# A change to a kernel

A Trainium2 kernel in Tile. Each change is traced through the code before it is run; then its result is given, and at the end why.

## The inputs

From the reference program:

~~~python
D_MODEL = 1024
BATCH = 1
SEQ = 256
DEPTH = 1
N_HEADS = 16
HEAD_DIM = 64
ATTN_WIDTH = N_HEADS * HEAD_DIM
KV_LATENT = 128
IDX_HEADS = 8
IDX_DIM = 64
TOPK_MAX = 256
Q_BLOCK = 128
RNN_WIDTH = 1024
RNN_BLOCKS = 16
RNN_BLOCK_DIM = RNN_WIDTH // RNN_BLOCKS
CONV_WIDTH = 4
LRU_C = 8.0
NORM_EPS = 1e-6
SPLITS = (ATTN_WIDTH, KV_LATENT, IDX_HEADS * IDX_DIM, IDX_DIM, IDX_HEADS, ATTN_WIDTH, RNN_WIDTH, RNN_WIDTH, 2 * D_MODEL)
IN_WIDTH = sum(SPLITS)
ROPE_THETA = 500000.0
MLA_HEADS = 8
MLA_NOPE = 64
MLA_ROPE = 32
MLA_V = 64
KV_LORA = 4 * MLA_V
Q_LORA = 3 * KV_LORA
ATTN_Q_BLOCK = 128
MOBA_HEADS = 8
MOBA_HD = 64
MOBA_ROT = MOBA_HD // 4
MOBA_BLOCK = 256
MOBA_TOPK = 3
MOBA_Q_CHUNK = 32
N_GROUPS = 4
EXPERTS_PER_GROUP = 8
N_EXPERTS = N_GROUPS * EXPERTS_PER_GROUP
EXPERT_TOPK = 2
EXPERT_FF = 256
EXPERT_BLOCK = 256
IN_WIDTH_2 = sum(IN_SPLITS)
_drawn_inputs = setup_inputs
def setup_inputs(seed=0):
    out = dict(first_inputs(seed))
    for name, value in second_inputs(seed + 1).items():
        if name != "x":
            out[name + "_2"] = value
    return out
def setup_inputs(seed=0):
    import zlib
    import numpy as np
    out = dict(_drawn_inputs(seed))
    spreads = {}
    factors = {'b_merge': 8.0,
     'kv_norm_gain': 8.0,
     'idx_ln_bias': 3.736,
     'conv_b': 2.815,
     'b_rg_a': 30.679,
     'b_rg_x': 8.0,
     'attn_norm_2': 7.525,
     'q_norm_2': 8.0,
     'kv_norm_2': 6.637,
     'b_router_group_2': 64.0,
     'final_norm_2': 21.599,
     'ffn_norm_2': 8.0,
     'b_router_expert_2': 21.76}
    for name, (base, spread) in spreads.items():
        noise = np.random.default_rng([zlib.crc32(name.encode()), seed]).standard_normal(out[name].shape)
        drawn = base * np.exp(spread * noise) if base else spread * noise
        out[name] = jnp.asarray(drawn.astype(out[name].dtype))
    for name, factor in factors.items():
        out[name] = (out[name] * factor).astype(out[name].dtype)
    return out
~~~

## The kernel

This version passes the check below. Parts that the changes do not touch are left out, as marked.

~~~python
from contextlib import ExitStack
import numpy as np
import concourse.bass as bass
import concourse.tile as tile
from concourse import mybir
from concourse._compat import with_exitstack
F32 = mybir.dt.float32
F32R = mybir.dt.float32r
I32 = mybir.dt.int32
AF = mybir.ActivationFunctionType
ALU = mybir.AluOpType
AX = mybir.AxisListType
PSUM = bass.MemoryType.PSUM
P = 128
T = 256
D = 1024
EPS = 1e-6
NEG = -1e30
TAKEN = -3e38
SLOT = 32
FILL = -2e38
NBIG, NHL, NMO, NS2, SPARE, POOLDIV = 19, 6, 4, 7, 1, 3
SLOPES = [2.0 ** (-0.5 * (h + 1)) for h in range(16)]
PIECES = [("A", 1600), ("qi0", 2048), ("qi1", 2048), ("xr0", 2048), ("rg", 1024)]
# ... lines 25 to 35 left out
DENSE = [n for n, _ in PIECES]
# ... lines 37 to 41 left out
QUARTERS = [(0, T), (T, T), (2 * T, T), (3 * T, T)]
LAST = [(0, T), (T, T), (2 * T, T), (3 * T, P), (3 * T + P, P)]
COLS = dict(PIECES)
OFFS = {}
# ... lines 46 to 49 left out
WTOTAL = _o
V_NORM, V_BM, V_CW, V_CB, V_BA, V_BX, V_FIN = 0, 8, 24, 56, 64, 72, 80
V_GF, V_GA2, V_QN, V_KN, V_FFN, V_HS = 88, 96, 104, 110, 112, 120
NV = 128
R_KV, R_LG, R_LB, R_RB = 0, 128, 192, 256
NR = 292
C_ID, C_TRI, C_IOTA = 0, 128, 256
NCA = 288
B_CM, B_DIST, B_RA, B_RB = 0, 256, 512, 640
NCB = 704
@with_exitstack
def tile_two_blocks(ctx: ExitStack, tc: tile.TileContext, w, xT_d, vecs_d, rows_d, consa_d, consb_d, wr_d, lam_d, out_d):
    nc = tc.nc
    cst = ctx.enter_context(tc.tile_pool(name="cst", bufs=1))
    s2p = ctx.enter_context(tc.tile_pool(name="s2p", bufs=NS2))
    tiny = ctx.enter_context(tc.tile_pool(name="tiny", bufs=4))
    bigp = ctx.enter_context(tc.tile_pool(name="bigp", bufs=NBIG))
    dense_stack = ExitStack()
    hlp = dense_stack.enter_context(tc.tile_pool(name="hlp", bufs=NHL))
    dn = dense_stack.enter_context(tc.tile_pool(name="dn", bufs=1))
    psum_stack = ExitStack()
    psp = psum_stack.enter_context(tc.tile_pool(name="psp", bufs=2, space=PSUM))
    live = [0]
    def gone(n):
        live[0] -= n
    def big(name, dt=F32, cols=2048):
        live[0] += 1
        return slot(name, dt, cols)
    def slot(name, dt=F32, cols=2048):
        return bigp.tile([P, cols], dt, tag="big", name=name)
    def big3(name, dt=F32, m=8):
        return big(name, dt).rearrange("p (m t) -> p m t", m=m)
    def s2(name, dt=F32, cols=512):
        return s2p.tile([P, cols], dt, tag="s2", name=name)
    def tn(n, name, dt=F32):
        return tiny.tile([P, n], dt, tag=f"tn{n}", name=name)
    def mmp(name):
        return psp.tile([P, 512], F32, tag="mm", name=name, bufs=3)
    def pst(name):
        return psp.tile([P, 512], F32, tag="t", name=name)
    def pso(name="po"):
        return psp.tile([P, 512], F32, tag="o", name=name, bufs=1)
# ... lines 92 to 94 left out
    def load(n, t, c0=0, c1=None):
        c = COLS[n]
        c1 = c1 or c
        nc.sync.dma_start(t[:, c0:c1], w[OFFS[n]:OFFS[n] + P * c].rearrange("(p c) -> p c", p=P)[:, c0:c1])
    mop = [None]
    def alloc(name):
        if (emitted[0] - len(DENSE)) % (NBIG - 1 + NMO) < NBIG - 1 or emitted[0] < len(DENSE):
            return slot(name)
        return mop[0].tile([P, 2048], F32, tag="mo", name=name, bufs=NMO)
    def ensure(upto):
        while emitted[0] <= upto:
            n = order[emitted[0]]
            raw[n] = alloc("w_" + n)
            if n == "dn7_3":
                load(n, raw[n], 0, 1024)
                load(n, raw[n], 1024, 2048)
            else:
                load(n, raw[n])
            emitted[0] += 1
    def piece(name):
        i = order.index(name)
        ensure(min(max(i + 1, i - 1 + NBIG - live[0] - SPARE), len(DENSE) - 1 + NBIG - 1))
        return raw[name]
    xT = big3("xT")
    vecs = cst.tile([P, NV], F32, name="vecs")
    consa = cst.tile([P, NCA], F32, name="consa")
    consb = dn.tile([P, NCB], F32, name="consb")
    rows = cst.tile([P, NR], F32, name="rows")
# ... lines 123 to 130 left out
    iota = consa[:, C_IOTA:C_IOTA + 32]
    cm = consb[:, B_CM:B_CM + T]
    dist = consb[:, B_DIST:B_DIST + T]
    ones = cst.tile([P, P], F32, name="ones")
    nc.vector.memset(ones, 1.0)
    nc.scalar.activation(cst.tile([P, 1], F32, name="warm"), ones[:, 0:1], AF.Exp)
    ropeA = consb[:, B_RA:B_RA + 128].rearrange("p (b c) -> p b c", b=2)
    ropeB = consb[:, B_RB:B_RB + 64].rearrange("p (b c) -> p b c", b=2)
    def vec(base, m):
        return vecs[:, base + m:base + m + 1]
    def rsqrt(v, n, y=None):
        if y is None:
            y = tn(n, "rs_y")
        t = tn(n, "rs_t")
        vh = tn(n, "rs_v")
        nc.vector.tensor_scalar(y.bitcast(I32), v.bitcast(I32), -0.5, float(0x5F3759DF), ALU.mult, ALU.add)
        nc.vector.tensor_scalar(vh, v, -0.5, None, ALU.mult)
        for _ in range(3):
            for i in range(n):
                nc.vector.scalar_tensor_tensor(t[:, i:i + 1], y[:, i:i + 1], vh[:, i:i + 1], y[:, i:i + 1], ALU.mult, ALU.mult)
            nc.vector.scalar_tensor_tensor(y, t, 1.5, y, ALU.add, ALU.mult)
        return y
    todo = []
    def tick(n=1):
        for _ in range(n):
            if todo:
                for f in todo.pop(0):
                    f()
    nsplit = [0]
    def split(view, nk, width, eng=None):
        hl = hlp.tile([P, 1024], F32R, tag="hl", name="hl")
        n = nk * width
        h, l = (hl[:, o:o + n].rearrange("p (k c) -> p k c", k=nk) for o in (0, 512))
        nsplit[0] += 1
        e = eng or (nc.gpsimd if nsplit[0] % POOLDIV == 0 else nc.vector)
        nc.scalar.activation(h, view, AF.Copy)
        e.tensor_tensor(l, view, h.bitcast(F32), ALU.subtract)
        return h, l
    def mm3(out, ah, al, bh, bl, ks, first=True, last=True):
        n = 3 * len(ks)
        i = 0
        for k in ks:
            for l_, r_ in ((ah, bh), (ah, bl)):
                nc.tensor.matmul(out, l_(k), r_(k), start=first and i == 0, stop=last and i == n - 1)
                i += 1
        for k in ks:
            nc.tensor.matmul(out, al(k), bh(k), start=first and i == 0, stop=last and i == n - 1)
            i += 1
    def at(t, off=0):
        return lambda k: t[:, off + k, :]
    def dense_fm(ps, name, rh, rl, nk=8, width=T, c0=0, late=False):
        wv = piece(name)[:, :nk * width].rearrange("p (k c) -> p k c", k=nk)
        def part(j, q):
            c = c0 + j * P
            h, l = split(wv[:, 4 * q:4 * q + 4, c:c + P], 4, P)
            return ps[:, j * T:(j + 1) * T], (lambda k: h[:, k - 4 * q, :]), (lambda k: l[:, k - 4 * q, :]), rh, rl
# ... lines 187 to 214 left out
    def bcast_s(col, tag, name):
        pt = pst("pb")
        dg = s2("dg")
        for b in range(2):
            nc.vector.tensor_scalar(dg[:, b * P:(b + 1) * P], ident, col[:, b:b + 1], None, ALU.mult)
            nc.tensor.matmul(pt[:, b * P:(b + 1) * P], ones, dg[:, b * P:(b + 1) * P], start=True, stop=True)
        t = dn.tile([P, T], F32, tag=tag, name=name)
        nc.vector.tensor_copy(t, pt[:, :T])
        return t
    def token_sums(groups):
        pt = pst("pts")
        for i, sqs in enumerate(groups):
            for b in range(2):
                for n, sq in enumerate(sqs):
                    nc.tensor.matmul(pt[:, 2 * i + b:2 * i + b + 1], sq[:, b * P:(b + 1) * P], ones[:, 0:1], start=n == 0, stop=n == len(sqs) - 1)
        return pt
    def bc2(t, m):
        return t.unsqueeze(1).to_broadcast([P, m, T])
    def v3(t, m=2):
        return t[:, :m * T].rearrange("p (m t) -> p m t", m=m)
    def split_out(dst_h, dst_l, src):
        nc.scalar.activation(dst_h, src, AF.Copy)
        nc.vector.tensor_tensor(dst_l, src, dst_h.bitcast(F32), ALU.subtract)
    BLK = ((0, P), (P, 3 * P))
    def attend(q_of, k_of, mask, scales, v_of, done):
        pr = []
        pT = []
        def logits():
            pss = [psp.tile([P, 512], F32, tag="s", name="ps_s") for _ in range(2)]
# ... lines 244 to 258 left out
        def transposes():
            for hd in range(2):
                pt = pst("pt")
                for i in range(3):
                    nc.tensor.transpose(pt[:, i * P:(i + 1) * P], pr[hd][:, i * P:(i + 1) * P], ident)
                t = s2("pT")
                nc.scalar.activation(t[:, :3 * P], pt[:, :3 * P], AF.Copy)
                pT.append(t)
        def values():
            po = pso()
            for hd in range(2):
                o = po[64 * hd:64 * hd + 64, :]
                nc.tensor.matmul(o[:, 0:T], v_of(hd, 0), pT[hd][:, 0:T], start=True, stop=False)
                nc.tensor.matmul(o[:, P:T], v_of(hd, 1), pT[hd][:, T:3 * P], start=False, stop=True)
            done(po)
        return logits, transposes, values
    def pairs(units):
        st = [[units[0][0]]]
        for m, u in enumerate(units):
            st += [[units[m + 1][0]] if m + 1 < len(units) else [], [u[1]], [u[2]]]
        return [x for x in st if x]
# ... lines 280 to 317 left out
    s_tok = cst.tile([P, 2], F32, name="s_tok")
    w8 = cst.tile([P, 16], F32, name="w8")
    def input_scale():
        pt = token_sums([[sqf[:, 0:T], sqf[:, T:2 * T]]])
        v = tn(2, "v")
        nc.vector.tensor_scalar(v, pt[:, 0:2], 1.0 / D, EPS, ALU.mult, ALU.add)
        rsqrt(v, 2, s_tok)
        gone(1)
        return bcast_s(s_tok, "u1f", "s_bc")
# ... lines 327 to 348 left out
    def ck_transpose():
        ptA = pst("ptA")
        for b in range(2):
            nc.tensor.transpose(ptA[:, b * P:(b + 1) * P], kdup[:, b, :], ident)
        for b in range(2):
            nc.tensor.transpose(ptA[:, T + b * P:T + (b + 1) * P], ctok[:, b, :], ident)
        nc.vector.tensor_copy(kT, ptA[:, 0:T])
        nc.vector.tensor_copy(cT, ptA[:, T:2 * T])
# ... lines 357 to 363 left out
    def index_scores(m):
        pss = [psp.tile([P, 512], F32, tag="s", name="ps_i") for _ in range(2)]
# ... lines 366 to 376 left out
    dm = dn.tile([P, 512], F32, tag="u2", name="dm")
    wk = s2("wk")
    def pick(r):
        for b, (c0, c1) in enumerate(BLK):
            src = sc if r == 0 else wk
            m8 = tn(8, "m8")
            nc.vector.max(m8, src[:, c0:c1])
            nc.vector.match_replace(wk[:, c0:c1], m8, src[:, c0:c1], TAKEN)
        if r == 7:
            nc.vector.tensor_scalar(wk[:, :3 * P], wk[:, :3 * P], -2e30, NEG, ALU.is_gt, ALU.mult)
            nc.vector.tensor_tensor(dm[:, 0:P], wk[:, 0:P], dist[:, P:T], ALU.add)
            nc.vector.tensor_tensor(dm[:, P:3 * P], wk[:, P:3 * P], dist, ALU.add)
    kv = {}
    def head_k(i):
        if i == 0:
            kv["k"] = big3("kTs")
        uu = raw["ukuv"]
        ps = pst("p_uk")
        for j in range(2):
            m = 2 * i + j
            nc.tensor.matmul(ps[:, j * T:(j + 1) * T], uu[:, m * P:(m + 1) * P], cT, start=True, stop=True)
        for j in range(2):
            m = 2 * i + j
            nc.scalar.activation(kv["k"][:, m, :], ps[:, j * T:(j + 1) * T], AF.Copy, scale=vec(V_HS, m))
    def head_v(i):
        if i == 0:
            kv["v"] = big3("vv", m=2)
        uu = raw["ukuv"]
        for b in range(2):
            ps = pst("p_uv")
            nc.tensor.matmul(ps, cT[:, b * P:(b + 1) * P], uu[:, 1024 + 512 * i:1536 + 512 * i], start=True, stop=True)
            nc.scalar.activation(kv["v"][:, b, 512 * i:512 * i + 512], ps, AF.Copy)
        gone(2 * i)
    hb = cst.tile([P, 32], F32, name="hb")
    sp4 = cst.tile([P, 8], F32, name="sp4")
    nsp4 = cst.tile([P, 8], F32, name="nsp4")
    nc.vector.tensor_scalar(hb[:, 0:16], vecs[:, V_BM:V_BM + 16], 0.5, None, ALU.mult)
    nc.vector.tensor_scalar(hb[:, 16:32], vecs[:, V_BA:V_BA + 16], 0.5, None, ALU.mult)
    lam = cst.tile([P, 8], F32, name="lam")
    nc.sync.dma_start(lam, lam_d)
    ab = tn(8, "ab")
    nlam = tn(8, "nlam")
    nc.vector.tensor_scalar(nlam, lam, -1.0, None, ALU.mult)
    nc.vector.tensor_tensor(ab, lam, nlam, ALU.min)
# ... lines 421 to 425 left out
    gfa = cst.tile([P, 8], F32, name="gfa")
    nc.vector.tensor_tensor(gfa, vecs[:, V_GF:V_GF + 8], vecs[:, V_GA2:V_GA2 + 8], ALU.mult)
    live[0] += 2
    wr = cst.tile([P, 8, 36], F32, name="wr")
    nc.sync.dma_start(wr, wr_d)
    nc.gpsimd.tensor_tensor(wr, wr, vecs[:, V_FFN:V_FFN + 8].unsqueeze(2).to_broadcast([P, 8, 36]), ALU.mult)
    rgv = raw["rg"][:, :1024].rearrange("p (m g j) -> p m g j", m=8, g=2)
    la = big3("la")
# ... lines 434 to 438 left out
    def rnn_conv(m):
        xr = xrt[m // 2][:, m % 2, :]
        xc = xcs[m] = s2("xc")
        nc.scalar.activation(xc[:, :T], xr[:, 3:259], AF.Identity, bias=vec(V_CB, m), scale=vec(V_CW, 3 * 8 + m))
        for kk in range(3):
            nc.vector.scalar_tensor_tensor(xc[:, :T], xr[:, kk:kk + T], vec(V_CW, kk * 8 + m), xc[:, :T], ALU.mult, ALU.add)
    def rnn_gate(m):
# ... lines 446 to 452 left out
        for g in range(2):
            nc.scalar.activation(rt[:, g * T:(g + 1) * T], pg[:, g * T:(g + 1) * T], AF.Tanh, bias=hb[:, 16 + 8 * g + m:17 + 8 * g + m], scale=0.5)
        tt = s2("tt")
        nc.scalar.activation(la[:, m, :], rt[:, 0:T], AF.Exp, bias=nsp4[:, m:m + 1], scale=nsp4[:, m:m + 1])
        nc.scalar.activation(tt[:, 0:T], rt[:, 0:T], AF.Tanh, bias=sp4[:, m:m + 1], scale=sp4[:, m:m + 1])
        nc.vector.tensor_scalar(tt[:, T:2 * T], tt[:, 0:T], 1.0, None, ALU.add)
        nc.vector.reciprocal(tt[:, T:2 * T], tt[:, T:2 * T])
# ... lines 460 to 462 left out
    def rnn_scan(m):
        if m == 0:
            nc.scalar.activation(yy, yy, AF.Sqrt, scale=1.0 / 16)
        nc.gpsimd.tensor_tensor(yy3[:, m, :], yy3[:, m, :], ix[:, m, :], ALU.mult)
        nc.vector.tensor_tensor_scan(ix[:, m, :], la[:, m, :], yy3[:, m, :], 0.0, ALU.mult, ALU.add)
        gone(2 * (m // 7))
    def L(f, *a):
        return lambda: f(*a)
    todo += [[ck_transpose], [L(index_scores, 0)], [L(index_scores, 1)], [L(index_scores, 2)], [L(index_scores, 3), L(rnn_conv, 0)]]
    for m in range(8):
        st = [[L(pick, m)], [L(rnn_gate, m)]]
        if m < 7:
            st[0].append(L(rnn_conv, m + 1))
        if m < 4:
            st[1].append(L(head_k, m))
        elif m < 6:
            st[1].append(L(head_v, m - 4))
        todo += st
    for i in range(4):
        ps = mmp("p_xr")
        dense_fm(ps, f"xr{i}", xhk, xlk)
        xr = s2("xr", cols=520).rearrange("p (m t) -> p m t", m=2)
        nc.gpsimd.memset(xr[:, :, 0:3], 0.0)
        nc.vector.tensor_tensor(xr[:, :, 3:259], v3(ps), bc2(s_bc, 2), ALU.mult)
# ... lines 487 to 495 left out
    def attn1(m):
        def done(po):
            if m == 0:
                att["o"] = big3("oT")
            nc.scalar.activation(att["o"][:, m, :], po[:, :T], AF.Copy, scale=0.5)
            gone(3 * (m // 7))
        return attend(lambda hd, b: qT[64 * hd:64 * hd + 64, m, b * P:(b + 1) * P],
                      lambda hd, n: kv["k"][64 * hd:64 * hd + 64, m, 0:n],
                      (dm[:, 0:P], dm[:, P:3 * P]), SLOPES[2 * m:2 * m + 2],
                      lambda hd, b: kv["v"][:, b, 64 * (2 * m + hd):64 * (2 * m + hd) + 64], done)
    st = pairs([attn1(m) for m in range(8)])
    for m in range(8):
        st[m].append(L(rnn_scan, m))
    todo += st
    def merge_gate(nm, base, i, dst):
        ps = mmp("p_" + nm)
        dense_fm(ps, f"{nm}{i}", xhk, xlk)
        g = s2("g")
        nc.vector.tensor_tensor(v3(g), v3(ps), bc2(s_bc, 2), ALU.mult)
        for j in range(2):
            m = 2 * i + j
            nc.scalar.activation(dst[:, m, :], g[:, j * T:(j + 1) * T], AF.Tanh, bias=hb[:, base + m:base + m + 1], scale=0.5)
        tick()
    def gated(nm, i, other, dh, dl):
        ps = mmp("p_" + nm)
        dense_fm(ps, f"{nm}{i}", xhk, xlk)
        sl = slice(2 * i, 2 * i + 2)
        g = s2("g")
        t = s2("gt")
        nc.vector.tensor_tensor(v3(g), v3(ps), bc2(s_bc, 2), ALU.mult)
        nc.scalar.activation(t, g, AF.Tanh, scale=0.5)
        nc.gpsimd.tensor_tensor(v3(g), v3(g), other()[:, sl, :], ALU.mult)
        nc.vector.scalar_tensor_tensor(t, t, 1.0, g, ALU.add, ALU.mult)
        split_out(dh[:, sl, :], dl[:, sl, :], v3(t))
        tick()
# ... lines 531 to 538 left out
    for i in range(4):
        gated("gr", i, lambda: ix, hgh, hgl)
    gone(1)
    merge_gate("ma", 0, 2, tma)
# ... lines 543 to 552 left out
    for i in range(4):
        gated("ga", i, lambda: att["o"], ogh, ogl)
    gone(1)
    merge_gate("ma", 0, 3, tma)
# ... lines 557 to 569 left out
    sq1 = dn.tile([P, 512], F32, tag="u2", name="sq1")
    for i in range(4):
        ps = mmp("p_wo")
        dense_fm(ps, f"wo{i}", at(mixh), at(mixl), late=i == 0)
        for j in range(2):
            m = 2 * i + j
            x1 = xT[:, m, :]
            nc.vector.scalar_tensor_tensor(x1, ps[:, j * T:(j + 1) * T], 0.5, x1, ALU.mult, ALU.add)
            nc.scalar.activation(hh[:, m, :], x1, AF.Copy, scale=gfa[:, m:m + 1])
            nc.vector.scalar_tensor_tensor(hl_[:, m, :], x1, gfa[:, m:m + 1], hh[:, m, :].bitcast(F32), ALU.mult, ALU.subtract)
        for j in range(2):
            m = 2 * i + j
            q = s2("q") if m else sq1
            nc.scalar.activation(q[:, 0:T], xT[:, m, :], AF.Square)
            nc.scalar.activation(q[:, T:2 * T], xT[:, m, :], AF.Square, scale=vec(V_GF, m))
            if m:
                nc.gpsimd.tensor_tensor(sq1, sq1, q[:, :512], ALU.add)
    gone(2)
    s1 = cst.tile([P, 2], F32, name="s1")
    s12 = cst.tile([P, 2], F32, name="s12")
    sbc = {}
    def block2_scale():
        pt = token_sums([[sq1[:, 0:T]], [sq1[:, T:2 * T]]])
        v = tn(2, "v")
        nc.vector.tensor_scalar(v, pt[:, 0:2], 1.0 / D, EPS, ALU.mult, ALU.add)
        rsqrt(v, 2, s1)
        v2 = tn(2, "v2")
        nc.vector.tensor_tensor(v2, s1, s1, ALU.mult)
        nc.vector.scalar_tensor_tensor(v2, v2, 1.0 / D, pt[:, 2:4], ALU.mult, ALU.mult)
        nc.vector.tensor_scalar(v2, v2, EPS, None, ALU.add)
        nc.vector.tensor_tensor(s12, rsqrt(v2, 2), s1, ALU.mult)
    def block2_bcast():
        sbc["12"] = bcast_s(s12, "u1f", "s12_bc")
        sbc["1"] = bcast_s(s1, "u1e", "s1_bc")
# ... lines 604 to 606 left out
    sq2 = dn.tile([P, 2, T], F32, tag="u2", name="sq2")
    for i in range(4):
        ps = mmp("p_cq")
        dense_fm(ps, f"cq{i}" if i < 3 else "ckv", hhk, hlk, late=i == 0)
        if i == 1:
            block2_scale()
        for j in range(2):
            m = 2 * i + j
            g = vec(V_QN, m)
            p_ = ps[:, j * T:(j + 1) * T]
            nc.scalar.activation(cqp[:, m, :], p_, AF.Copy, scale=g)
            nc.vector.scalar_tensor_tensor(cql[:, m, :], p_, g, cqp[:, m, :].bitcast(F32), ALU.mult, ALU.subtract)
        q = s2("q")
        nc.scalar.activation(q[:, :512], ps, AF.Square)
        if i in (0, 3):
            nc.gpsimd.tensor_tensor(sq2[:, i // 3, :], q[:, 0:T], q[:, T:2 * T], ALU.add)
        else:
            for j in range(2):
                nc.gpsimd.tensor_tensor(sq2[:, 0, :], sq2[:, 0, :], q[:, j * T:(j + 1) * T], ALU.add)
# ... lines 626 to 628 left out
    def put_o(which, m, po):
        if m == 0:
            obo[which] = big3("o" + which, F32R)
        split_out(obo[which][:, m, :], obo[which][:, 4 + m, :], po[:, :T])
        gone((3 if which == "a" else 2) * (m // 3))
    def rope_tm(X, H, rot, tab, eng=None):
        eng = eng or nc.vector
        half = rot // 2
        t = s2("rope")[:, :H * rot].rearrange("p (h r) -> p h r", h=H)
        bc = lambda a, n: a.unsqueeze(1).to_broadcast([P, H, n])
        eng.tensor_tensor(t[:, :, 0:half], X[:, :, half:rot], bc(tab[:, rot:rot + half], half), ALU.mult)
        eng.tensor_tensor(t[:, :, half:rot], X[:, :, 0:half], bc(tab[:, rot + half:2 * rot], half), ALU.mult)
        eng.tensor_tensor(X, X, bc(tab[:, 0:rot], rot), ALU.mult)
        eng.tensor_tensor(X, X, t, ALU.add)
    krt = dn.tile([P, 2, 32], F32, name="krt")
    sqk = cst.tile([P, 4], F32, name="sqk")
    ps = mmp("p_kr")
    h, l = split(piece("kr")[:, :256].rearrange("p (k c) -> p k c", k=8), 8, 32)
    mm3(ps[0:32, 0:T], lambda k: h[:, k, :], lambda k: l[:, k, :], hhk, hlk, range(8))
    krf = dn.tile([32, T], F32, tag="u1g", name="krf")
    nc.scalar.activation(krf, ps[0:32, 0:T], AF.Copy)
    def key_rope():
        pt = pst("ptk")
        for b in range(2):
            nc.tensor.transpose(pt[:, 32 * b:32 * b + 32], krf[:, b * P:(b + 1) * P], ident[0:32, 0:32])
        for b in range(2):
            nc.vector.tensor_scalar(krt[:, b, :], pt[:, 32 * b:32 * b + 32], s12[:, b:b + 1], None, ALU.mult)
            rope_tm(krt[:, b, :].unsqueeze(1), 1, 32, ropeA[:, b, :])
    def latent_scales():
        s12q = tn(2, "s12q")
        nc.vector.tensor_tensor(s12q, s12, s12, ALU.mult)
        pt = token_sums([[sq2[:, 0, :]], [sq2[:, 1, :]]])
        vq = tn(4, "vq")
        for i, dim in ((0, 768), (1, 256)):
            nc.vector.scalar_tensor_tensor(vq[:, 2 * i:2 * i + 2], s12q, 1.0 / dim, pt[:, 2 * i:2 * i + 2], ALU.mult, ALU.mult)
        nc.vector.tensor_scalar(vq, vq, EPS, None, ALU.add)
        rq = rsqrt(vq, 4)
        for i in range(2):
            nc.vector.tensor_tensor(sqk[:, 2 * i:2 * i + 2], rq[:, 2 * i:2 * i + 2], s12, ALU.mult)
# ... lines 668 to 670 left out
    for i in range(3):
# ... lines 672 to 678 left out
        for b in range(2):
            nc.scalar.activation(qtm[:, b, i * T:(i + 1) * T], ps[:, b * T:(b + 1) * T], AF.Copy, scale=sqk[:, b:b + 1])
        tick()
    wv = piece("ukv").rearrange("p (k c) -> p k c", k=2)
    for i in range(2):
        hl2 = [split(wv[:, k:k + 1, 512 * i:512 * i + 512], 1, 512) for k in range(2)]
        for b in range(2):
            ps = mmp("p_ukv")
            mm3(ps, lambda k: cqp[:, 6 + k, b * P:(b + 1) * P], lambda k: cql[:, 6 + k, b * P:(b + 1) * P],
                lambda k: hl2[k][0][:, 0, :], lambda k: hl2[k][1][:, 0, :], range(2))
            p4 = ps.rearrange("p (h c) -> p h c", h=4)
            nc.scalar.activation(ktm[:, b, 4 * i:4 * i + 4, 0:64], p4[:, :, 0:64], AF.Copy, scale=sqk[:, 2 + b:3 + b])
            nc.scalar.activation(vm[:, b, 256 * i:256 * i + 256].rearrange("p (h c) -> p h c", h=4), p4[:, :, 64:128], AF.Copy, scale=sqk[:, 2 + b:3 + b])
        tick()
    gone(2)
    def mla_rope(b):
        rope_tm(qtm[:, b, :].rearrange("p (h c) -> p h c", c=96)[:, :, 64:96], 8, 32, ropeA[:, b, :])
        nc.gpsimd.tensor_copy(ktm[:, b, :, 64:96], krt[:, b, :].unsqueeze(1).to_broadcast([P, 8, 32]))
    mla = {}
    def mla_T(i):
        if i == 0:
            mla["q"] = big3("qTm")
            mla["k"] = big3("kTm")
        for src, dst in ((qtm, mla["q"]), (ktm.rearrange("p b h c -> p b (h c)"), mla["k"])):
            pt = pst("ptm")
            for j in range(2):
                for b in range(2):
                    c = (2 * i + j) * 96
                    nc.tensor.transpose(pt[0:96, j * T + b * P:j * T + (b + 1) * P], src[:, b, c:c + 96], ident)
            nc.vector.tensor_copy(dst[0:96, 2 * i:2 * i + 2, :], v3(pt)[0:96])
        gone(2 * (i // 3))
    def attn_mla(m):
        return attend(lambda hd, b: mla["q"][0:96, 2 * m + hd, b * P:(b + 1) * P],
                      lambda hd, n: mla["k"][0:96, 2 * m + hd, 0:n],
                      cmask, [96.0 ** -0.5] * 2,
                      lambda hd, b: vm[:, b, 64 * (2 * m + hd):64 * (2 * m + hd) + 64],
                      lambda po: put_o("a", m, po))
    mla_rope(0)
    mla_rope(1)
    st = pairs([attn_mla(m) for m in range(4)])
    todo += [[L(mla_T, 0)]]
    for m in range(1, 4):
        st[3 * m - 3].append(L(mla_T, m))
    todo += st
    qkt = big3("qkt", m=2)
    vb = big3("vb", m=2)
    for i in range(6):
        ps = mmp("p_qkv")
        dense_tm((ps, ps), f"{'qkv'[i // 2]}b{i % 2}", hh, hl_)
        for b in range(2):
            dst = qkt[:, b, i * T:(i + 1) * T] if i < 4 else vb[:, b, (i - 4) * T:(i - 3) * T]
            nc.scalar.activation(dst, ps[:, b * T:(b + 1) * T], AF.Copy, scale=s12[:, b:b + 1])
        tick()
    tok = {}
    def residual(i, b):
        if i == 0 and b == 0:
            tok["x2"] = big3("x2", m=2)
        if b == 0:
            for j in range(4):
                m = 4 * i + j
                nc.vector.scalar_tensor_tensor(xT[:, m, :], xT[:, m, :], vec(V_GF, m), sbc["1"], ALU.mult, ALU.mult)
        pt = pst("ptx")
        for j in range(4):
            nc.tensor.transpose(pt[:, j * P:(j + 1) * P], xT[:, 4 * i + j, b * P:(b + 1) * P], ident)
        nc.scalar.activation(tok["x2"][:, b, 512 * i:512 * i + 512], pt, AF.Copy)
        gone(i * b)
    def moba_rope(b):
        rope_tm(qkt[:, b, :].rearrange("p (h c) -> p h c", c=64)[:, :, 0:16], 16, 16, ropeB[:, b, :])
    def moba_T(i):
        if i == 0:
            kv["m"] = big3("qkT")
        pt = pst("ptq")
        for j in range(2):
            for b in range(2):
                c = (2 * i + j) * P
                nc.tensor.transpose(pt[:, j * T + b * P:j * T + (b + 1) * P], qkt[:, b, c:c + P], ident)
        nc.vector.tensor_copy(kv["m"][:, 2 * i:2 * i + 2, :], v3(pt))
        gone(i // 3)
    def attn_moba(m):
        return attend(lambda hd, b: kv["m"][64 * hd:64 * hd + 64, m, b * P:(b + 1) * P],
                      lambda hd, n: kv["m"][64 * hd:64 * hd + 64, 4 + m, 0:n],
                      cmask, [64.0 ** -0.5] * 2,
                      lambda hd, b: vb[:, b, 64 * (2 * m + hd):64 * (2 * m + hd) + 64],
                      lambda po: put_o("b", m, po))
    moba_rope(0)
    moba_rope(1)
# ... lines 765 to 767 left out
    def gate2(nm, i, dst):
        ps = mmp("p_" + nm)
        dense_fm(ps, f"{nm}{i}", hhk, hlk)
        g = s2("g")
        nc.vector.tensor_tensor(v3(g), v3(ps), bc2(sbc["12"], 2), ALU.mult)
        nc.scalar.activation(dst[:, 2 * i:2 * i + 2, :], v3(g), AF.Tanh, scale=0.5)
        tick()
    def out2(which, i, j):
        ps = mmp("p_o" + which)
        o = obo[which]
        dense_fm(ps, f"o{which}{i}", at(o), at(o, 4), 4, 512, T * j)
        return ps, slice(4 * i + 2 * j, 4 * i + 2 * j + 2)
# ... lines 780 to 792 left out
    tick(len(todo))
    x2 = tok["x2"]
    m2h = big3("m2h", F32R)
    m2l = big3("m2l", F32R)
    for i in range(2):
        for j in range(2):
            ps, m = out2("b", i, j)
            mt = s2("mt")
            nc.vector.scalar_tensor_tensor(v3(mt), tgb[:, m, :], 1.0, v3(ps), ALU.add, ALU.mult)
            (nc.vector if i * j else nc.gpsimd).tensor_tensor(v3(mt), v3(mt), tga[:, m, :], ALU.add)
            split_out(m2h[:, m, :], m2l[:, m, :], v3(mt))
    gone(3)
    def rtile(n, name, dt=F32):
        return cst.tile([P, 2, n], dt, name="r_" + name)
# ... lines 807 to 812 left out
    trir = cst.tile([P, 2, P], F32R, name="trir")
    nc.gpsimd.tensor_copy(trir[:, 0, :], tri)
    nc.gpsimd.tensor_copy(trir[:, 1, :], ones)
    ssx = cst.tile([P, 2, 4], F32, name="ssx")
    s3 = cst.tile([P, 2], F32, name="s3")
    plg = [pso("plg"), psp.tile([P, 512], F32, tag="s", name="plg")]
    vpre = tn(2, "vpre")
    for i in range(4):
        last = i == 3
        pss = [mmp("p_w2"), psp.tile([P, 512], F32, tag="s", name="p_w2")] if last else [mmp("p_w2")] * 2
        dense_tm(pss, f"w2{i}", m2h, m2l)
        for b in range(2):
            xs = x2[:, b, i * T:(i + 1) * T]
            nc.vector.scalar_tensor_tensor(xs, pss[b][:, (0 if last else b * T):][:, :T], 0.5, xs, ALU.mult, ALU.add)
            j2 = s2("j2")
            nc.scalar.activation(j2[:, :T], xs, AF.Square, accum_out=ssx[:, b, i:i + 1])
            pt = pst("ptr")
            for j in range(2):
                k = 2 * i + j
                nc.tensor.transpose(pt[:, j * P:(j + 1) * P], x2[:, b, k * P:(k + 1) * P], ident)
            t = s2("x2T")
            nc.vector.tensor_copy(t[:, :T], pt[:, :T])
# ... lines 835 to 837 left out
            if last:
                vx = tn(1, "vx")
                nc.vector.scalar_tensor_tensor(vx, ssx[:, b, 3:4], 1.0 / D, vpre[:, b:b + 1], ALU.mult, ALU.add)
                rsqrt(vx, 1, s3[:, b:b + 1])
                nc.vector.scalar_tensor_tensor(lg[:, b, 0:36], plg[b][:, 0:36], s3[:, b:b + 1], rows[:, R_RB:R_RB + 36], ALU.mult, ALU.add)
        if i == 2:
            nc.vector.tensor_reduce(vpre, ssx[:, :, 0:3], AX.X, ALU.add)
            nc.vector.tensor_scalar(vpre, vpre, 1.0 / D, EPS, ALU.mult, ALU.add)
    dense_stack.close()
    mop[0] = ctx.enter_context(tc.tile_pool(name="mo", bufs=1, reuse_waits="tile"))
# ... lines 848 to 856 left out
    nc.vector.tensor_tensor(em[:, :, 0:32].rearrange("p b (g e) -> p b g e", g=4), lg[:, :, 0:32].rearrange("p b (g e) -> p b g e", g=4),
                            gneg.unsqueeze(3).to_broadcast([P, 2, 4, 8]), ALU.add)
    m8 = rtile(8, "m8")
    for b in range(2):
        nc.vector.max(m8[:, b, :], em[:, b, 0:32])
    nc.vector.tensor_copy(top[:, :, 0:2], m8[:, :, 0:2])
    for b in range(2):
        nc.vector.match_replace(ex[:, b, :], top[:, b, :], em[:, b, :], TAKEN)
    Aa = rtile(32, "A", F32R)
    nc.vector.tensor_scalar(Aa, ex[:, :, 0:32], TAKEN, None, ALU.is_equal)
    pp = pst("p_pos")
    nc.tensor.matmul(pp[:, 0:32], trir[:, 0, :], Aa[:, 0, :], start=True, stop=True)
    nc.tensor.matmul(pp[:, 32:64], trir[:, 1, :], Aa[:, 0, :], start=True, stop=False)
    nc.tensor.matmul(pp[:, 32:64], trir[:, 0, :], Aa[:, 1, :], start=False, stop=True)
    pc = pst("p_cnt")
    nc.tensor.matmul(pc[:, 0:32], trir[:, 1, :], Aa[:, 0, :], start=True, stop=False)
    nc.tensor.matmul(pc[:, 0:32], trir[:, 1, :], Aa[:, 1, :], start=False, stop=True)
    far = rtile(32, "far")
    nc.vector.tensor_scalar(far, ex[:, :, 0:32], TAKEN, 4096.0, ALU.not_equal, ALU.mult)
    pos = rtile(32, "pos")
    nc.vector.tensor_tensor(pos, far, pp[:, 0:64].rearrange("p (b e) -> p b e", b=2), ALU.add)
    def weights():
        ge = rtile(4, "ge")
        nc.vector.tensor_tensor(ge, gl, gtop[:, :, 0:1].to_broadcast([P, 2, 4]), ALU.subtract)
        nc.scalar.activation(ge, ge, AF.Exp)
        sg = rtile(1, "sg")
        nc.vector.tensor_reduce(sg, ge, AX.X, ALU.add)
        Ww = rtile(32, "W")
        nc.vector.tensor_tensor(Ww, em[:, :, 0:32], m8[:, :, 0:1].to_broadcast([P, 2, 32]), ALU.subtract)
        nc.scalar.activation(Ww, Ww, AF.Exp)
        nc.vector.tensor_tensor(Ww, Ww, Aa.bitcast(F32), ALU.mult)
        sw = rtile(1, "sw")
        nc.vector.tensor_reduce(sw, Ww, AX.X, ALU.add)
        nc.vector.tensor_tensor(sw, sw, sg, ALU.mult)
        nc.vector.reciprocal(sw, sw)
        nc.vector.tensor_tensor(Ww, Ww, sw.to_broadcast([P, 2, 32]), ALU.mult)
        return Ww
    nri = cst.tile([P, 1], I32, name="nri")
    def rounds():
        cmx = tn(1, "cmx")
        nc.vector.tensor_reduce(cmx, pc[:, 0:32], AX.X, ALU.max)
        thr = tn(8, "thr")
        nc.vector.tensor_scalar(thr[:, 0:7], iota[:, 1:8], float(SLOT), cmx, ALU.mult, ALU.is_lt)
        nrf = tn(1, "nrf")
        nc.vector.tensor_reduce(nrf, thr[:, 0:7], AX.X, ALU.add)
        nc.vector.tensor_copy(nri, nrf)
    gain4 = [vecs[:, V_FFN + 4 * i:V_FFN + 4 * i + 4].unsqueeze(2).to_broadcast([P, 4, P]) for i in range(2)]
    def one_hot(out, b, q, col):
        for e in range(4):
            nc.vector.tensor_scalar(out[:, e, :], iota, pos[:, b, 4 * q + e:4 * q + e + 1], col(e), ALU.is_equal, ALU.mult)
    def gather(q, psm):
        G = s2("G", cols=256).rearrange("p (b e s) -> p b e s", b=2, e=4)
        for b in range(2):
            one_hot(G[:, b], b, q, lambda e: s3[:, b:b + 1])
        xg = []
        def half(i):
            px = psm.tile([P, 512], F32, tag="m", name="px", bufs=3)
            for j in range(4):
                k = 4 * i + j
                for b in range(2):
                    nc.tensor.matmul(px[:, j * P:(j + 1) * P], x2[:, b, k * P:(k + 1) * P], G[:, b].rearrange("p e s -> p (e s)"), start=b == 0, stop=b == 1)
            xe = s2("xe")
            nc.vector.tensor_tensor(xe.rearrange("p (k s) -> p k s", k=4), px.rearrange("p (k s) -> p k s", k=4), gain4[i], ALU.mult)
            xg.append(xe)
        return half, xg
    def spread(q, psm, Ww):
        GW = s2("GW", cols=256).rearrange("p (b e s) -> p b e s", b=2, e=4)
        for b in range(2):
            one_hot(GW[:, b], b, q, lambda e: Ww[:, b, 4 * q + e:4 * q + e + 1])
        pw = psm.tile([P, 512], F32, tag="m", name="pw", bufs=3)
        for b in range(2):
            nc.tensor.transpose(pw[:, b * P:(b + 1) * P], GW[:, b].rearrange("p e s -> p (e s)"), ident)
        gwT = s2("gwT")
        nc.scalar.activation(gwT[:, :T], pw[:, :T], AF.Copy, scale=0.5)
        return gwT
    def products(q, get, psm, half, xg, fresh):
        pgu = psm.tile([P, 512], F32, tag="g", name="pgu", bufs=1)
        for k in range(8):
            if fresh and k % 4 == 0:
                half(k // 4)
            wgu = get(f"gu{q}_{k}")
            for j in range(4):
                nc.tensor.matmul(pgu[32 * j:32 * j + 32, :], xg[k // 4][:, (k % 4) * P + 32 * j:(k % 4) * P + 32 * j + 32], wgu[:, 512 * j:512 * j + 512], start=k == 0, stop=k == 7, tile_position=(0, 32 * j))
        th = s2("th")
        nc.scalar.activation(th[:, :T], pgu[:, :T], AF.Tanh, scale=0.5)
        nc.vector.scalar_tensor_tensor(th[:, :T], th[:, :T], 1.0, pgu[:, :T], ALU.add, ALU.mult)
        nc.vector.tensor_tensor(th[:, :T], th[:, :T], pgu[:, T:2 * T], ALU.mult)
        return th
    def outputs(q, get, psm, th, gwT, add):
        ph = psm.tile([P, 512], F32, tag="m", name="ph", bufs=3)
        for i in range(2):
            nc.tensor.transpose(ph[:, i * P:(i + 1) * P], th[:, i * P:(i + 1) * P], ident)
        hT_ = s2("hT_")
        nc.vector.tensor_copy(hT_[:, :T], ph[:, :T])
        def down(c, n):
            py = psm.tile([P, 512], F32, tag="m", name="py", bufs=3)
            wd = get(f"dn{q}_{c // T}")
            o = 8 * (c % T)
            for kf in range(2):
                for j in range(4):
                    nc.tensor.matmul(py[32 * j:32 * j + 32, 0:n], hT_[:, kf * P + 32 * j:kf * P + 32 * j + 32], wd[:, o:o + n], start=kf == 0, stop=kf == 1, tile_position=(0, 32 * j))
                    o += n
            ys = s2("ys")
            nc.vector.tensor_copy(ys[:, :n], py[:, :n])
            return ys
        cols = LAST if q == 7 else QUARTERS
        ys = down(*cols[0])
        for i, (c, n) in enumerate(cols):
            nxt = down(*cols[i + 1]) if i + 1 < len(cols) else None
            for b in range(2):
                add(b, c, n, gwT[:, b * P:(b + 1) * P], ys[:, :n])
            ys = nxt
    def store(xg, ssf):
        vp = tn(2, "vp")
        sf = tn(2, "sf")
        nc.vector.tensor_reduce(vp, ssf[:, :, 0:4], AX.X, ALU.add)
        nc.vector.tensor_scalar(vp, vp, 1.0 / D, EPS, ALU.mult, ALU.add)
        for b in range(2):
            vf = tn(1, "vf")
            nc.vector.scalar_tensor_tensor(vf, ssf[:, b, 4:5], 1.0 / D, vp[:, b:b + 1], ALU.mult, ALU.add)
            rsqrt(vf, 1, sf[:, b:b + 1])
        for b in range(2):
            for i in range(2):
                sl = slice(512 * i, 512 * i + 512)
                if i:
                    nc.scalar.activation(xg[:, b, sl], xg[:, b, sl], AF.Copy, scale=sf[:, b:b + 1])
                else:
                    nc.vector.tensor_scalar(xg[:, b, sl], xg[:, b, sl], sf[:, b:b + 1], None, ALU.mult)
                (nc.scalar if i else nc.sync).dma_start(out_d[b * P:(b + 1) * P, sl], xg[:, b, sl])
    def add_to(pool, xo, b, c, n, lhsT, rhs):
        pa = pool.tile([P, 512], F32, tag="m", name="pa", bufs=3)
        nc.tensor.matmul(pa[:, :n], lhsT, rhs, start=True, stop=True)
        sl = slice(c, c + n)
        nc.vector.tensor_tensor(xo[:, b, sl], xo[:, b, sl], pa[:, :n], ALU.add)
    def finish(xo, xg, fin, ssf, b, c, n):
        sl = slice(c, c + n)
        j2 = s2("j2")
        i = [c for c, _ in LAST].index(c)
        nc.scalar.activation(j2[:, :n], xo[:, b, sl], AF.Square, accum_out=ssf[:, b, i:i + 1])
        nc.gpsimd.tensor_tensor(xg[:, b, sl], xo[:, b, sl], fin[:, sl], ALU.mult)
    def final_gain(psm):
        fin = big("fin")[:, 0:D]
        for i in range(2):
            dg = s2("dgf")
            pf = psm.tile([P, 512], F32, tag="m", name="pf", bufs=3)
            for j in range(4):
                sl = slice(j * P, (j + 1) * P)
                nc.vector.tensor_scalar(dg[:, sl], ident, vec(V_FIN, 4 * i + j), None, ALU.mult)
            nc.tensor.matmul(pf, ones, dg[:, 0:512], start=True, stop=True)
            nc.scalar.activation(fin[:, 512 * i:512 * i + 512], pf, AF.Copy)
        return fin
    ssf = cst.tile([P, 2, 5], F32, name="ssf")
    psum_stack.close()
    with tc.tile_pool(name="psm", bufs=1, space=PSUM) as psm:
        acc = psm.tile([P, 2, 2, 512], F32, tag="acc", name="acc", bufs=1)
        def add(q):
            def f(b, c, n, lhsT, rhs):
                nc.tensor.matmul(acc[:, b, c // 512, c % 512:c % 512 + n], lhsT, rhs, start=q == 0 and c % 512 == 0, stop=q == 6 and c % 512 == T)
            return f
        def add_last(b, c, n, lhsT, rhs):
            add_to(psm, xo, b, c, n, lhsT, rhs)
            finish(xo, xg, fin, ssf, b, c, n)
        def get(n):
            return raw[n]
        th = products(0, get, psm, *gather(0, psm), True)
        Ww = weights()
        rounds()
        gwT = spread(0, psm, Ww)
        for q in range(1, 8):
            half, xe = gather(q, psm)
            half(0)
            half(1)
            nxt = products(q, get, psm, half, xe, False), spread(q, psm, Ww)
            outputs(q - 1, get, psm, th, gwT, add(q - 1))
            th, gwT = nxt
        xo = big3("xo", m=2)
        xg = big3("xg", m=2)
        for b in range(2):
            for i in range(2):
                sl = slice(512 * i, 512 * i + 512)
                nc.vector.tensor_tensor(xo[:, b, sl], x2[:, b, sl], acc[:, b, i, :], ALU.add)
        fin = final_gain(psm)
        outputs(7, get, psm, th, gwT, add_last)
        store(xg, ssf)
    nrv = nc.values_load(nri[0:1, 0:1], min_val=0, max_val=7)
    with tc.For_i(0, nrv, 1):
        with tc.tile_pool(name="psl", bufs=1, space=PSUM) as psl:
            nc.vector.tensor_scalar(pos, pos, -float(SLOT), None, ALU.add)
            for q in range(8):
                def get_again(n):
                    if n not in again:
                        again[n] = big("l_" + n)
                        load(n, again[n])
                    return again[n]
                def add_again(b, c, n, lhsT, rhs):
                    add_to(psl, xo, b, c, n, lhsT, rhs)
                    if q == 7:
                        finish(xo, xg, fin, ssf, b, c, n)
                again = {}
                th = products(q, get_again, psl, *gather(q, psl), True)
                outputs(q, get_again, psl, th, spread(q, psl, Ww), add_again)
            store(xg, ssf)
KV = 128
def _kcols(a, k):
    return a.reshape(k, P, a.shape[1]).transpose(1, 0, 2)
def _constants():
    f = np.float32
    ca = np.zeros((P, NCA), f)
    p = np.arange(P)[:, None]
    ca[:, C_ID:C_ID + P] = np.eye(P)
    ca[:, C_TRI:C_TRI + P] = p < np.arange(P)[None, :]
    ca[:, C_IOTA:C_IOTA + 32] = np.arange(32)[None, :]
    j = np.arange(T)[None, :]
    d = j - p - P
    cb = np.zeros((P, NCB), f)
    cb[:, B_CM:B_CM + T] = np.where(d <= 0, 0.0, NEG)
    cb[:, B_DIST:B_DIST + T] = np.where(d <= 0, d, NEG)
    for rot, base in ((32, B_RA), (16, B_RB)):
        half = rot // 2
        inv = np.power(500000.0, -np.arange(half, dtype=np.float64) / half).astype(f)
        ang = (np.arange(T, dtype=f)[:, None] * inv[None, :]).astype(f).astype(np.float64)
        c, s = np.cos(ang).astype(f), np.sin(ang).astype(f)
        tab = np.concatenate([c, c, -s, s], axis=1).reshape(2, P, 2 * rot)
        cb[:, base:base + 4 * rot] = tab.transpose(1, 0, 2).reshape(P, 4 * rot)
    return ca, cb
def _pack(i):
    i = {k: np.asarray(v) for k, v in i.items()}
    f = np.float32
    win = _kcols(i["w_in"][0], 8)
    out = {}
    out["A"] = np.concatenate([win[:, :, 1024:1152], win[:, :, 1664:1736]], axis=2)
    def blocks(name, a, n, width=T):
        for j in range(n):
            out[f"{name}{j}"] = a[:, :, j * width:(j + 1) * width]
    blocks("qi", win[:, :, 1152:1664], 2)
    blocks("xr", win[:, :, 2760:3784], 4)
    blocks("q", win[:, :, 0:1024], 4)
    blocks("ga", win[:, :, 1736:2760], 4)
    blocks("gr", win[:, :, 3784:4808], 4)
    blocks("ma", win[:, :, 4808:5832], 4)
    blocks("mr", win[:, :, 5832:6856], 4)
    uk = i["w_uk"][0].transpose(1, 0, 2).reshape(P, 1024)
    uv = i["w_uv"][0].transpose(1, 0, 2).reshape(P, 1024)
    out["ukuv"] = np.concatenate([uk, uv], axis=1)
    rg = np.stack([i[nm][0].reshape(8, P, 64) for nm in ("w_rg_a", "w_rg_x")], axis=1)
    out["rg"] = rg.transpose(2, 0, 1, 3)
# ... lines 1103 to 1120 left out
    for q in range(8):
# ... lines 1122 to 1125 left out
        for h in range(4):
            s = 2 if q == 7 and h == 3 else 1
            a = wd[4 * q:4 * q + 4, :, h * T:(h + 1) * T].reshape(4, 2, P, s, T // s)
            out[f"dn{q}_{h}"] = a.transpose(2, 3, 1, 0, 4)
    w = np.empty(WTOTAL, f)
    for n, c in PIECES:
        w[OFFS[n]:OFFS[n] + P * c] = out[n].reshape(-1)
    vecs = np.zeros((P, NV), f)
    def put(base, a):
        a = a.reshape(-1, P).T
        vecs[:, base:base + a.shape[1]] = a
    put(V_NORM, i["norm_gain"])
    put(V_BM, i["b_merge"])
# ... lines 1139 to 1146 left out
    put(V_KN, i["kv_norm_2"])
    put(V_FFN, i["ffn_norm_2"])
    for h in range(16):
        vecs[64 * (h % 2):64 * (h % 2) + 64, V_HS + h // 2] = 0.125 / SLOPES[h]
    rows = np.concatenate([i["kv_norm_gain"][0], i["idx_ln_gain"][0], i["idx_ln_bias"][0],
                           i["b_router_expert_2"][0].reshape(-1), i["b_router_group_2"][0]]).reshape(1, NR)
# ... lines 1153 to 1155 left out
    ca, cb = _constants()
    return [("w", w), ("xT", xT), ("vecs", vecs), ("rows", rows), ("consa", ca), ("consb", cb), ("wr", wr), ("lam", i["lru_lambda"].reshape(8, P).T)]
def kernel(**inputs):
    import concourse.bacc as _bacc
    import concourse.tile as _tile
    from concourse import mybir as _mybir
    from concourse.bass_utils import run_bass_kernel_spmd as _run
    nc = _bacc.Bacc("TRN2", target_bir_lowering=False, num_devices=1)
    arrays, args = {}, []
    for name, a in _pack(inputs):
        a = np.ascontiguousarray(a)
        arrays[f"in_{name}_dram"] = a
        args.append(nc.dram_tensor(f"in_{name}_dram", a.shape, _mybir.dt.from_np(a.dtype), kind="ExternalInput").ap())
    args.append(nc.dram_tensor("out_0_dram", (T, D), _mybir.dt.float32, kind="ExternalOutput").ap())
# ... lines 1170 to 1174 left out
~~~

## The check

Each version is built for the chip and then run in the instruction-level simulator with its race detector on. The run must end, and the outputs must be finite and agree with the reference within bounds. A version can fail by a data race, a semaphore race, a deadlock, NaN or inf, wrong values, a read of memory that it has not written, or a refusal by the build. The simulator fills memory that was never written with NaN and refuses most reads of bytes that still belong to an earlier tile. Tile gives a tile its slot at its first write; tiles of one tag take their slots in the order in which the code first writes them, while other ready work may be reordered; a deadlock over slots is found when the kernel is built.

## Change 1, to the kernel above

~~~diff
--- before.py
+++ after.py
@@ -900,54 +900,65 @@
         nrf = tn(1, "nrf")
         nc.vector.tensor_reduce(nrf, thr[:, 0:7], AX.X, ALU.add)
         nc.vector.tensor_copy(nri, nrf)
-    gain4 = [vecs[:, V_FFN + 4 * i:V_FFN + 4 * i + 4].unsqueeze(2).to_broadcast([P, 4, P]) for i in range(2)]
-    def one_hot(out, b, q, col):
-        for e in range(4):
-            nc.vector.tensor_scalar(out[:, e, :], iota, pos[:, b, 4 * q + e:4 * q + e + 1], col(e), ALU.is_equal, ALU.mult)
+    gain2 = [vecs[:, V_FFN + 2 * i:V_FFN + 2 * i + 2].unsqueeze(2).to_broadcast([P, 2, P]) for i in range(4)]
+    def one_hot(name, q):
+        G = s2(name, cols=256).rearrange("p (b e s) -> p b e s", b=2, e=4)
+        for b in range(2):
+            sh = [P, 4, SLOT]
+            nc.vector.tensor_tensor(G[:, b], pos[:, b, 4 * q:4 * q + 4].unsqueeze(2).to_broadcast(sh), iota.unsqueeze(1).to_broadcast(sh), ALU.is_equal)
+        return G
     def gather(q, psm):
-        G = s2("G", cols=256).rearrange("p (b e s) -> p b e s", b=2, e=4)
-        for b in range(2):
-            one_hot(G[:, b], b, q, lambda e: s3[:, b:b + 1])
-        xg = []
-        def half(i):
+        G = one_hot("G", q).rearrange("p b e s -> p b (e s)")
+        xg = s2("xg", cols=1024).rearrange("p (k s) -> p k s", k=8)
+        def part(i):
             px = psm.tile([P, 512], F32, tag="m", name="px", bufs=3)
-            for j in range(4):
-                k = 4 * i + j
+            for j in range(2):
                 for b in range(2):
-                    nc.tensor.matmul(px[:, j * P:(j + 1) * P], x2[:, b, k * P:(k + 1) * P], G[:, b].rearrange("p e s -> p (e s)"), start=b == 0, stop=b == 1)
-            xe = s2("xe")
-            nc.vector.tensor_tensor(xe.rearrange("p (k s) -> p k s", k=4), px.rearrange("p (k s) -> p k s", k=4), gain4[i], ALU.mult)
-            xg.append(xe)
-        return half, xg
+                    k = 2 * i + j
+                    nc.tensor.matmul(px[:, j * P:(j + 1) * P], x2[:, b, k * P:(k + 1) * P], G[:, b], start=b == 0, stop=b == 1)
+            nc.vector.tensor_tensor(xg[:, 2 * i:2 * i + 2, :], px[:, :T].rearrange("p (k s) -> p k s", k=2), gain2[i], ALU.mult)
+        def scales():
+            pn = psm.tile([P, 512], F32, tag="m", name="pn", bufs=3)
+            for b in range(2):
+                nc.tensor.matmul(pn[:, 0:1], G[:, b], s3[:, b:b + 1], start=b == 0, stop=b == 1)
+            ss = tn(2, "ss")
+            nc.vector.tensor_scalar(ss[:, 0:1], pn[:, 0:1], 0.5, None, ALU.mult)
+            nc.vector.tensor_tensor(ss[:, 1:2], ss[:, 0:1], ss[:, 0:1], ALU.mult)
+            return ss
+        return part, scales, xg
     def spread(q, psm, Ww):
-        GW = s2("GW", cols=256).rearrange("p (b e s) -> p b e s", b=2, e=4)
-        for b in range(2):
-            one_hot(GW[:, b], b, q, lambda e: Ww[:, b, 4 * q + e:4 * q + e + 1])
+        GW = one_hot("GW", q)
+        for b in range(2):
+            nc.vector.tensor_tensor(GW[:, b], GW[:, b], Ww[:, b, 4 * q:4 * q + 4].unsqueeze(2).to_broadcast([P, 4, SLOT]), ALU.mult)
         pw = psm.tile([P, 512], F32, tag="m", name="pw", bufs=3)
         for b in range(2):
             nc.tensor.transpose(pw[:, b * P:(b + 1) * P], GW[:, b].rearrange("p e s -> p (e s)"), ident)
         gwT = s2("gwT")
-        nc.scalar.activation(gwT[:, :T], pw[:, :T], AF.Copy, scale=0.5)
+        nc.scalar.activation(gwT[:, :T], pw[:, :T], AF.Copy, scale=2.0)
         return gwT
-    def products(q, get, psm, half, xg, fresh):
+    def products(q, get, psm, part, scales, xg, fresh):
         pgu = psm.tile([P, 512], F32, tag="g", name="pgu", bufs=1)
+        ss = None if fresh else scales()
         for k in range(8):
-            if fresh and k % 4 == 0:
-                half(k // 4)
+            if fresh and k % 2 == 0:
+                part(k // 2)
             wgu = get(f"gu{q}_{k}")
             for j in range(4):
-                nc.tensor.matmul(pgu[32 * j:32 * j + 32, :], xg[k // 4][:, (k % 4) * P + 32 * j:(k % 4) * P + 32 * j + 32], wgu[:, 512 * j:512 * j + 512], start=k == 0, stop=k == 7, tile_position=(0, 32 * j))
+                nc.tensor.matmul(pgu[32 * j:32 * j + 32, :], xg[:, k, 32 * j:32 * j + 32], wgu[:, 512 * j:512 * j + 512], start=k == 0, stop=k == 7, tile_position=(0, 32 * j))
+        ss = ss or scales()
         th = s2("th")
-        nc.scalar.activation(th[:, :T], pgu[:, :T], AF.Tanh, scale=0.5)
+        nc.scalar.activation(th[:, :T], pgu[:, :T], AF.Tanh, scale=ss[:, 0:1])
         nc.vector.scalar_tensor_tensor(th[:, :T], th[:, :T], 1.0, pgu[:, :T], ALU.add, ALU.mult)
-        nc.vector.tensor_tensor(th[:, :T], th[:, :T], pgu[:, T:2 * T], ALU.mult)
+        nc.vector.scalar_tensor_tensor(th[:, :T], th[:, :T], ss[:, 1:2], pgu[:, T:2 * T], ALU.mult, ALU.mult)
         return th
-    def outputs(q, get, psm, th, gwT, add):
+    def hidden(psm, th):
         ph = psm.tile([P, 512], F32, tag="m", name="ph", bufs=3)
         for i in range(2):
             nc.tensor.transpose(ph[:, i * P:(i + 1) * P], th[:, i * P:(i + 1) * P], ident)
         hT_ = s2("hT_")
         nc.vector.tensor_copy(hT_[:, :T], ph[:, :T])
+        return hT_
+    def outputs(q, get, psm, hT_, gwT, add):
         def down(c, n):
             py = psm.tile([P, 512], F32, tag="m", name="py", bufs=3)
             wd = get(f"dn{q}_{c // T}")
@@ -1023,20 +1034,24 @@
         rounds()
         gwT = spread(0, psm, Ww)
         for q in range(1, 8):
-            half, xe = gather(q, psm)
-            half(0)
-            half(1)
-            nxt = products(q, get, psm, half, xe, False), spread(q, psm, Ww)
-            outputs(q - 1, get, psm, th, gwT, add(q - 1))
-            th, gwT = nxt
+            part, scales, xe = gather(q, psm)
+            for i in range(4):
+                part(i)
+            hT_ = hidden(psm, th)
+            th = products(q, get, psm, part, scales, xe, False)
+            nxt = spread(q, psm, Ww)
+            if q == 7:
+                fin = final_gain(psm)
+            outputs(q - 1, get, psm, hT_, gwT, add(q - 1))
+            gwT = nxt
+        hT_ = hidden(psm, th)
         xo = big3("xo", m=2)
         xg = big3("xg", m=2)
         for b in range(2):
             for i in range(2):
                 sl = slice(512 * i, 512 * i + 512)
                 nc.vector.tensor_tensor(xo[:, b, sl], x2[:, b, sl], acc[:, b, i, :], ALU.add)
-        fin = final_gain(psm)
-        outputs(7, get, psm, th, gwT, add_last)
+        outputs(7, get, psm, hT_, gwT, add_last)
         store(xg, ssf)
     nrv = nc.values_load(nri[0:1, 0:1], min_val=0, max_val=7)
     with tc.For_i(0, nrv, 1):
@@ -1054,7 +1069,7 @@
                         finish(xo, xg, fin, ssf, b, c, n)
                 again = {}
                 th = products(q, get_again, psl, *gather(q, psl), True)
-                outputs(q, get_again, psl, th, spread(q, psl, Ww), add_again)
+                outputs(q, get_again, psl, hidden(psl, th), spread(q, psl, Ww), add_again)
             store(xg, ssf)
 KV = 128
 def _kcols(a, k):
~~~

### Trace

1. The hunks in order.
 - `gain4` becomes `gain2`: four views of `vecs`, each [P, 2, P].
 - `one_hot` now allocates its own tile (pool tag "s2", 256 columns) and makes it with two broadcast `tensor_tensor` compares of `pos` against `iota`.
 - `gather`: the two `xe` tiles (tag "s2", 512 columns) become one `xg = s2("xg", cols=1024)`. Four `part` calls use PSUM tag "m". `scales` uses one "m" bank and a `tn2` tile.
 - `spread`: the weights are multiplied in afterwards, and the copy scale goes from 0.5 to 2.0.
 - `products`: reads `xg[:, k, ...]`, and `ss` enters the Tanh and the last multiply.
 - `outputs`: its head moves into `hidden`.
 - The driver: `hidden` runs before `products`, `final_gain` moves into trip q = 7, and the loop call is adapted.

2. Arithmetic of the scales. Before, G held s = `s3` of the token, so pgu held s·g and s·u; the result was (tanh(s·g/2)+1)·s·g·s·u, times 0.5 in `gwT`. Now pgu holds g and u. `ss[:, 0:1]` is s/2 and `ss[:, 1:2]` is s²/4. Tanh gets g·s/2, the product is (tanh+1)·g·u·s²/4, and 2.0·(1/4) = 0.5. The values agree.

3. Is `pn` the scale of the right slot? `G[:, b]` is [128 tokens, 128 (e s)] as stationary and `s3[:, b:b + 1]` is the moving column, so pn row 32e+s sums the `s3` of the tokens in that slot. Positions within one expert are distinct, so a slot holds at most one token. pgu rows are `32 * j` plus slot, the same order. An empty slot gives 0, with g = u = 0, which stays finite.

4. Shapes. `pos[:, b, 4q:4q+4].unsqueeze(2)` broadcast to [P, 4, 32] matches `iota.unsqueeze(1)`, 32 columns. For i = 3, `part` writes `xg[:, 6:8, :]` from `px[:, :256]` and `gain2[3]` reads `V_FFN + 6` to `+ 8`. `xg[:, 7, 96:128]` is in bounds. VectorE takes at most one tensor from PSUM in each new instruction: `px` with `gain2`, `pn` with an immediate, `pgu` with `th` and `ss` in SBUF. The operands are legal.

5. PSUM. `acc` takes 4 banks, "m" takes 3 and "g" one: 8, unchanged. `px` uses half a bank and is read at once by the multiply; `pn` likewise. Each accumulation pair b = 0, 1 is finished before the next pair starts in that bank, so the start flag of j = 1 clears only bits of a finished sum. In the fresh trip, k = 0 calls part(0) before the pgu group; the later parts go to other banks. No bits of pgu are cleared.

6. Calls. `gather` returns `part, scales, xg`; `products(q, get, psm, part, scales, xg, fresh)` receives them from `*gather(...)` in that order. `ss = ss or scales()` calls `scales` after k = 7 in the fresh case. In trip q = 1, `hidden(psm, th)` reads the `th` of q = 0 before the name is rebound. After trip 7, `hT_ = hidden(psm, th)` is that of q = 7. All names are written first.

7. `fin` earlier: could its "big" slot wait on later work? In trip q = 7 it is requested after `products(7, ...)`, whose gu reads, and those of all earlier q, are already in the code. So a gu slot is released without `outputs(6)`. `add_last` reads `fin` later. How the weight pieces beyond `DENSE` are emitted is left out, but the order of `fin` before `xo` and `xg` closes no cycle on the printed lines.

8. Slots of tag "s2" at bufs = 7. In trip q the tiles are G, xg, hT_, th, GW, gwT, ys. G dies after `scales`, xg after k = 7, hT_ and the old gwT at `outputs(q-1)`. Around `outputs` the live ones are hT_, old gwT, th, new gwT, and two ys: 6. At q = 7 `dgf` comes before them, with hT_, th and two gwT live. Seven suffice.

9. Size of tag "s2". Slots share one size, the maximum over the tag. The largest printed use before was `s2("xr", cols=520)`: 2080 bytes. `s2("xg", cols=1024)` needs 4096 bytes. With `NS2` still 7, the pool goes from 14560 to 28672 bytes per partition, 14112 more. Does it fit? The Trainium skill's SBUF page gives 224 KiB active less 16 KiB of descriptor scratch: about 208 KiB, 212992 bytes.

10. The sum in the expert phase, per partition.
 - "big": 19 · 8192 = 155648.
 - "mo": `NMO` = 4 slots of 8192 = 32768, opened after `dense_stack.close()`.
 - "s2": 28672.
 - Three together: 217088 bytes, already 4096 above 212992.
 - `cst`: vecs 512, consa 1152, rows 1168, ones 512, wr 1152, trir 1024, A, far, pos and W 256 each, em and ex 320 each, lg 352, and small ones: about 8 KiB. `tiny`: 4 printed tags of 4 slots, at least 512 with 32-byte padding.
 - Total near 226000 bytes.
 The old total is near 155648 + 32768 + 14560 + 9000 = 211976, about 1 KiB under 212992. So the passing version agrees with that limit and has no room for 14112 more.

11. Could a left-out "s2" tile already have been 1024 columns wide? Then the passing version would itself hold 217088 bytes in three pools, above the limit it passed. The growth is therefore real. Could the "s2" space be borrowed from the dense pools? `s2p` is entered before `dense_stack` and lives to the end, so its size counts in both phases. In the dense phase, `hlp` takes 6 · 4096 = 24576, and `dn` holds consb 2816, u2 2048, u1e, u1f and u1g 1024 each, and krt 256: 32 KiB in all. That phase overflows too: 155648 + 28672 + 24576 = 208896, plus `dn` of at least 8192 gives 217088 before `cst`.

12. Weighing. The arithmetic, PSUM use, slot order and operands close. The one fault is space: `s2("xg", cols=1024)` widens all seven slots, and the pools outgrow the partition by about 13 KB in both phases. It does not depend on schedule and is met at allocation, before any run. The remaining uncertainty is whether the builder reserves the full 16 KiB, since about 226000 bytes would fit in 224 KiB (229376). The forecast is a refusal by the build for lack of SBUF space.

Verdict before the run: the build refuses it (chance of passing: 8 in 100).

### Result

The version was refused by the build.

~~~text
ValueError: Not enough space for pool "hlp" with 24 kb per partition, max_allocated=0 in MemoryType.SB. There was 18.6875 kb per partition left
  Pool allocated at kernel.py:68
  line 1186, in kernel: tile_two_blocks(tc, *args)
~~~

## Trying a fix

Steps 9 and 11 found this: `s2("xg", cols=1024)` widens the seven slots by 14112 bytes, 13.78 kb. `hlp` needs 24 kb and finds 18.6875; without the growth it would find 32.46875. Two 512-column tiles supply the same storage without widening the slots.

~~~diff
--- before.py
+++ after.py
@@ -910,5 +910,5 @@
     def gather(q, psm):
         G = one_hot("G", q).rearrange("p b e s -> p b (e s)")
-        xg = s2("xg", cols=1024).rearrange("p (k s) -> p k s", k=8)
+        xg = [s2("xg").rearrange("p (k s) -> p k s", k=4) for _ in range(2)]
         def part(i):
             px = psm.tile([P, 512], F32, tag="m", name="px", bufs=3)
@@ -917,5 +917,6 @@
                     k = 2 * i + j
                     nc.tensor.matmul(px[:, j * P:(j + 1) * P], x2[:, b, k * P:(k + 1) * P], G[:, b], start=b == 0, stop=b == 1)
-            nc.vector.tensor_tensor(xg[:, 2 * i:2 * i + 2, :], px[:, :T].rearrange("p (k s) -> p k s", k=2), gain2[i], ALU.mult)
+            o = 2 * (i % 2)
+            nc.vector.tensor_tensor(xg[i // 2][:, o:o + 2, :], px[:, :T].rearrange("p (k s) -> p k s", k=2), gain2[i], ALU.mult)
         def scales():
             pn = psm.tile([P, 512], F32, tag="m", name="pn", bufs=3)
@@ -945,5 +946,5 @@
             wgu = get(f"gu{q}_{k}")
             for j in range(4):
-                nc.tensor.matmul(pgu[32 * j:32 * j + 32, :], xg[:, k, 32 * j:32 * j + 32], wgu[:, 512 * j:512 * j + 512], start=k == 0, stop=k == 7, tile_position=(0, 32 * j))
+                nc.tensor.matmul(pgu[32 * j:32 * j + 32, :], xg[k // 4][:, k % 4, 32 * j:32 * j + 32], wgu[:, 512 * j:512 * j + 512], start=k == 0, stop=k == 7, tile_position=(0, 32 * j))
         ss = ss or scales()
         th = s2("th")
~~~

The widest printed `s2` tile is again the 520-column `xr`, so `hlp` fits and about 8.47 kb stays for `dn`, as before the change. The added tile raises the count: `th`, `gwT`, `G`, two `xg` and `hT_` make six live of seven slots, and six around `outputs`. Residual risks are the earlier `fin` and the truth test of a tile view in `ss or scales()`; both look sound, so a pass is likely. Chance of passing: 88 in 100.

The patched version passed the check.

The run confirms that the pools and the added tile fit, and that the earlier `fin` and `ss or scales()` pass the check; the patched version was not run on a chip. The patch cures the fault, since the wide slots are no longer requested. It gives up the single 1024-column `xg` and keeps the four parts and the new scales. The three hunks form one patch.

## Why change 1 failed

Tiles of one tag share `bufs` slots sized to the largest, and a pool holds its space for as long as it is open. This comes from Tile's tag sharing; the refusal comes from the message. Before the change, no printed tile of this tag was wider than 520 columns, and the same pools had passed.

On a chip. The build refuses this version, so no program exists and nothing reaches a chip.

The trace in hindsight. Step 9 decided it: all seven slots take the width of the widest tile. Step 11 carried it into the dense phase, where the message places the refusal; step 10 had counted the expert phase first.

Step 12's open doubt, whether the 16 KiB is reserved, is settled in effect: with the full 224 KiB, `cst` and `tiny` would have to hold 25920 bytes, far above the printed tiles. With 208 KiB, which the Trainium skill's SBUF page gives, they would hold 9536, close to them.

The totals for `cst` and `dn` in steps 10 and 11 were estimates resting partly on left-out lines, and step 7 on the unseen emission of the weight pieces. The patched version kept that order and the scale arithmetic, and passed.

To carry over. When a change widens one tile of a shared tag, multiply the tag's new greatest width by its slot count and, for each phase of that pool's life, add it to the pools open in that phase, including phases that never use the tile.
